# A change to a kernel

A Trainium2 kernel in raw Bass. Each change is traced through the code before it is run; then its result is given, and at the end why.

## The inputs

From the reference program:

~~~python
D_MODEL = 1024
BATCH = 1
SEQ = 1024
DEPTH = 1
D_MIX = 2 * D_MODEL
D_A = D_MIX // 2
D_B = D_MIX - D_A
A_GROUPS = 8
A_GROUP_DIM = D_A // A_GROUPS
A_CHUNK = 128
B_HEADS = 4
B_DK = D_B // 2 // B_HEADS
B_DV = D_B // B_HEADS
B_GATE_RANK = 16
B_GATE_TAU = 16.0
B_CHUNK = 64
D_IN = 3 * D_A + 2 * B_HEADS * B_DK + 2 * D_B + B_GATE_RANK
EPS = 1e-6
_first_inputs = first_inputs
_narrow_inputs = first_inputs
D_PLE = 256
M_HEADS = 4
M_HEAD_DIM = 128
M_WIDTH = M_HEADS * M_HEAD_DIM
M_CONV = 5
M_CHUNK = 64
N_GATE = 4 * M_HEADS
A_HEADS = 8
A_KV_HEADS = 2
A_HEAD_DIM = 64
A_WIDTH = A_HEADS * A_HEAD_DIM
A_KV_WIDTH = A_KV_HEADS * A_HEAD_DIM
A_GROUP = A_HEADS // A_KV_HEADS
WINDOW = 128
A_BLOCK = 128
MIX_WIDTH = M_WIDTH + A_WIDTH
IN_WIDTH = 4 * M_WIDTH + N_GATE + A_WIDTH + 2 * A_KV_WIDTH
D_FF = ((-(-8 * D_MODEL // 3) + 255) // 256) * 256
ALPHA = (2 * DEPTH) ** 0.25
BETA = (8 * DEPTH) ** -0.25
LN_EPS = 1e-5
MH_EPS = 1e-6
_first_inputs_2 = second_inputs
def setup_inputs(seed=0):
    out = dict(first_inputs(seed))
    for name, value in second_inputs(seed + 1).items():
        if name != "x":
            out[name + "_2"] = value
    for name, value in third_inputs(seed + 2).items():
        if name != "x":
            out[name + "_3"] = value
    return out
def setup_inputs(seed=0):
    import zlib
    import numpy as np
    out = dict(_drawn_inputs(seed))
    spreads = {}
    factors = {}
    for name, (base, spread) in spreads.items():
        noise = np.random.default_rng([zlib.crc32(name.encode()), seed]).standard_normal(out[name].shape)
        drawn = base * np.exp(spread * noise) if base else spread * noise
        out[name] = __import__('jax').numpy.asarray(drawn.astype(out[name].dtype))
    for name, factor in factors.items():
        out[name] = (out[name] * factor).astype(out[name].dtype)
    return out
~~~

## The kernel

This version passes the check below. Parts that the changes do not touch are left out, as marked.

~~~python
import math
from contextlib import ExitStack
import concourse.bass as bass
from concourse import mybir
P = 128
S = 1024
HALF = 512
DT = 8
F32 = mybir.dt.float32
F32R = mybir.dt.float32r
ACT = mybir.ActivationFunctionType
ALU = mybir.AluOpType
# ... lines 13 to 20 left out
PLACES = {}
class Phase:
    def __init__(self, nc, name, side="left"):
        self.nc, self.name, self.side, self.stack, self.sems = nc, name, side, ExitStack(), []
# ... lines 25 to 34 left out
    def sb(self, name, shape, dt=F32):
# ... lines 36 to 41 left out
        PLACES[got.name] = self.nc.sbuf_base - size if self.side == "left" else self.nc.sbuf_top
        return got
    def ps(self, name, shape, dt=F32):
        return self.stack.enter_context(self.nc.psum_tensor(f"{self.name}_{name}", shape, dt))
    def sem(self, name):
        self.sems.append(self.stack.enter_context(self.nc.semaphore(f"{self.name}_{name}")))
        return self.sems[-1]
# ... lines 49 to 53 left out
    def __init__(self, ph, name, KT, within=None, over=None):
# ... lines 55 to 62 left out
    def rows(self, k):
        return self.hi[:, k, :], self.lo[:, k, :]
class Ahead:
    def __init__(self, nc, ph, name, landed):
        self.tile, self.landed, self.count = ph.sb(name, [P, S]), landed, [16 * n for n in landed.used]
        self.raw = [self.tile[:, i * HALF:(i + 1) * HALF] for i in range(2)]
# ... lines 69 to 73 left out
    def wait(self, engine, i, count):
        engine.wait_ge(self.landed.sems[i], count[i])
class Landed:
    def __init__(self, ph):
        self.sems, self.used = [ph.sem(f"ahead_landed{i}") for i in range(2)], [0, 0]
def halves_of(w):
    return [w[:, i * HALF:(i + 1) * HALF] for i in range(2)]
# ... lines 81 to 83 left out
    for x, pair, k in blocks:
        nc.scalar.activation(pair.hi[:, k, :], x[:, k, :], ACT.Copy).then_inc(rounded, 1)
def split_low(nc, ve, blocks, rounded, split_done, done=0):
    for n, (x, pair, k) in enumerate(blocks):
# ... lines 88 to 90 left out
    def __init__(self, w, KT, rhs, NB, act=None, dve=None, late=None, pairs=False, pads=0):
        assert NB % 2 == 0 and NB >= 4
        self.w, self.KT, self.rhs, self.NB, self.J = w, KT, rhs, NB, NB // 2
        self.act, self.dve, self.late, self.pairs, self.pads = act, dve, late, pairs, pads
ASIDE_BLOCK = 10.9
def project_chain(nc, name, stages, splits=(), join=None, block_sum=None, lead_of=None, ahead=None, aside=None):
# ... lines 97 to 99 left out
    begin, acts, at, acted = [], [], 0, 0
# ... lines 101 to 107 left out
        raw = [ph.sb(f"raw{i}", [P, KT_MAX * P]) if ahead is None or i else ahead.tile for i in range(2)]
        fetched = list(ahead.count) if ahead is not None else None
        wh = [ph.sb(f"wh{i}", [P, KT_MAX * P], F32R) for i in range(2)]
        wl = [ph.sb(f"wl{i}", [P, KT_MAX * P], F32R) for i in range(2)]
        tmp = [ph.sb(f"tmp{i}", [P, S + 2 * pads]) for i in range(2)] if acted else [None] * 2
        conv = [ph.sb(f"conv{i}", [P, S]) for i in range(2)] if pads else [None] * 2
        space = ph.ps("space", [P, (2 if lead_of is None else 4) * S])
        acc = [space[:, i * S:(i + 1) * S] for i in range(2)]
# ... lines 116 to 123 left out
        rounded = ph.sem("rounded")
# ... lines 125 to 366 left out
                def _(pool):
                    weave(beside.sums(pool, nc.gpsimd))
            if join is not None:
                @block.gpsimd
                def _(pool):
                    pool.wait_ge(acc_ready, at)
                    join_blocks(nc.gpsimd, join, range(5, DT))
def join_blocks(engine, join, blocks):
    pair, x = join
# ... lines 376 to 390 left out
    return Stage(w, DT, rhs, NB, act=copy, dve=convolve, late=silu, pads=PAD)
def copy_stage(nc, w, rhs, NB, dst, func=ACT.Copy):
    return Stage(w, DT, rhs, NB, act=lambda n, acc, tmp: nc.scalar.activation(dst[:, n, :], acc[:], func))
def add_stage(nc, w, KT, rhs, NB, dst):
    return Stage(w, KT, rhs, NB, dve=lambda n, acc, tmp, conv: nc.vector.tensor_tensor(dst[:, n, :], dst[:, n, :], acc[:], ALU.add))
class Aside:
    def __init__(self, scalar=(), vector=None, tensor=None, sync=None):
        self.scalar, self.vector, self.tensor, self.sync = scalar, vector, tensor, sync
# ... lines 399 to 404 left out
        first = min(due, key=lambda i: (due[i], i))
# ... lines 406 to 408 left out
    def __init__(self, ph, name, pair, weights, takes, plan, slots=2, lead=8.0, ahead=None, fetched=False, after=None):
        self.nc, self.pair, self.weights, self.takes, self.plan, self.slots, self.lead = ph.nc, pair, weights, takes, plan, slots, lead
        self.ahead, self.first, self.next = ahead, list(ahead.count) if fetched else None, after
        self.raw = [ph.sb(f"{name}_raw{i}", [P, self.PIECE])[:] for i in range(2)] if ahead is None else ahead.raw
        self.wh = [ph.sb(f"{name}_wh{i}", [P, DT * P], F32R) for i in range(slots)]
        self.wl = [ph.sb(f"{name}_wl{i}", [P, DT * P], F32R) for i in range(slots)]
        self.acc = [ph.ps(f"{name}_acc{i}", [P, HALF]) for i in range(2)]
        self.landed = [ph.sem(f"{name}_landed{i}") for i in range(2)]
# ... lines 417 to 424 left out
        at = start + i * length / 4 - self.lead
# ... lines 426 to 430 left out
        for n, (b, i, cols) in enumerate(self.pieces()):
# ... lines 432 to 443 left out
        for n, (b, i, cols) in enumerate(self.pieces()):
# ... lines 445 to 458 left out
        for n, (b, i, cols) in enumerate(self.pieces()):
# ... lines 460 to 491 left out
    def __init__(self, ph, name, feed, taps_of, bias_of, out_of, before=None, slots=2):
        self.nc, self.feed, self.taps_of, self.bias_of, self.out_of, self.before, self.slots = ph.nc, feed, taps_of, bias_of, out_of, before, slots
        self.rows = [ph.sb(f"{name}_rows{i}", [P, S + 2 * PAD]) for i in range(slots)]
        self.padded = ph.sem(f"{name}_padded")
        self.tapped, self.smoothed = ph.sem(f"{name}_tapped"), ph.sem(f"{name}_smoothed")
        self.order = {}
# ... lines 498 to 511 left out
        for rows in self.rows:
# ... lines 513 to 551 left out
def out_projection(nc, name, w, mixes, x, block_sum, x_pair=None, ahead=None):
# ... lines 553 to 568 left out
    def __init__(self, nc, ph, name, consts, tables, banks, x, out, g, b, eps, centre_at, scale_at, scale_step, sums=None, free=(), sq=None, paired=True, second_at=0.0, rows=None, halves=(0, 1)):
        self.nc, self.consts, self.x, self.out, self.g, self.b, self.eps = nc, consts, x, out, g, b, eps
# ... lines 571 to 573 left out
        self.sums, self.free, self.second_at, self.halves = sums, free, second_at, halves
        self.sq = free[0].sq if free else sq or [ph.sb(f"{name}_sq{i}", [P, HALF]) for i in range(self.SQUARES)]
        self.rows = rows or [ph.sb(f"{name}_rows{h}", [DT // 2, P]) for h in range(2)]
        self.meaned = [ph.sem(f"{name}_meaned{h}") for h in range(2)]
        self.centred, self.squared, self.summed = (ph.sem(f"{name}_{what}") for what in ("centred", "squared", "summed"))
# ... lines 579 to 594 left out
        tile, before = self.sums
# ... lines 596 to 633 left out
        each = 2 if self.paired is not None else 1
# ... lines 635 to 687 left out
    def __init__(self, nc, ph, name, x, pair, at, step, ready, read=None):
        self.nc, self.x, self.pair, self.at, self.step, self.ready, self.read = nc, x, pair, at, step, ready, read
        self.rounded = ph.sem(f"{name}_rounded")
        self.low = [ph.sem(f"{name}_low{i}") for i in range(2)]
# ... lines 692 to 710 left out
    def wait(self, pe, h, k):
        pe.wait_ge(self.low[k % 2], DT // 2 * h + k // 2 + 1)
def norm_tables(nc, ph, consts, inside=None):
# ... lines 714 to 717 left out
    landed = ph.sem("tables_landed")
    def loads(sp):
        yield -41.0
        sp.dma_start(pick[:].rearrange("p a b -> p (a b)"), consts["pick_rows"]).then_inc(landed, 16)
        sp.dma_start(spread[:].rearrange("p a b -> p (a b)"), consts["spread_rows"]).then_inc(landed, 16)
    return (pick, spread, landed), loads
class Lead:
    def __init__(self, nc, ph, consts, bank, inside, x, pair, block_sum, g, b, first=None):
# ... lines 726 to 730 left out
        self.first, self.weights_at, self.wait = first, 12.6, self.split.wait
# ... lines 732 to 738 left out
    def sync(self, sp):
        return [self.table_loads(sp)] + ([self.first.loads(sp)] if self.first is not None else [])
# ... lines 741 to 750 left out
class Embedding:
    KT, AT, EACH = 2, 7.5, 3.7
    def __init__(self, nc, ph, bank, inside, w, source, base, pair):
        self.nc, self.bank, self.w, self.source, self.base, self.pair = nc, bank, w, source, base, pair
        C = self.KT * P
        self.raw = [inside(f"emb_raw{i}", [P, C], 3 * S + i * C) for i in range(2)]
        self.wh = [inside(f"emb_wh{i}", [P, C], 3 * S + (2 + i) * C, F32R) for i in range(2)]
        self.wl = [inside(f"emb_wl{i}", [P, C], 4 * S + i * C, F32R) for i in range(2)]
        self.p_landed, self.w_landed = [ph.sem(f"emb_p_landed{h}") for h in range(2)], [ph.sem(f"emb_w_landed{i}") for i in range(2)]
        self.p_high, self.p_low = ph.sem("emb_p_high"), ph.sem("emb_p_low")
        self.w_high, self.w_low = ph.sem("emb_w_high"), ph.sem("emb_w_low")
        self.ready, self.taken = [ph.sem(f"emb_ready{h}") for h in range(2)], [ph.sem(f"emb_taken{h}") for h in range(2)]
    def end(self):
        return self.AT + self.EACH * DT
# ... lines 765 to 840 left out
    def __init__(self, nc, name, KT, high, low):
        self.hi = nc.alloc_sbuf_tensor_at(f"{name}_hi", [P, KT, S], F32R, offset=high)
        self.lo = nc.alloc_sbuf_tensor_at(f"{name}_lo", [P, KT, S], F32R, offset=low)
# ... lines 844 to 872 left out
    def end(self, s, o):
        return self.at[self.pos[s, o] + 1]
# ... lines 875 to 898 left out
    def derived_at(self, n):
        if n < self.slots:
            return self.begin + self.step * n
        return max(self.plan.at[n - self.slots + 1] + 0.3, self.begin + self.step * n)
# ... lines 903 to 952 left out
class FastInputs:
    def __init__(self, nc, ph, plan, x, weights):
        self.nc, self.plan, self.weights = nc, plan, weights
        KQ = FAST_ROWS
# ... lines 957 to 969 left out
class FastLeadInputs:
# ... lines 971 to 988 left out
    def source(self, o, k):
        if o in ("B11", "B21"):
            return self.x[:, k if o == "B11" else FAST_ROWS + k, 0:HALF]
        return self.inputs.full[o][:, k]
# ... lines 993 to 1012 left out
    def lowering(self, o, ve):
        for k in range(FAST_ROWS):
# ... lines 1015 to 1026 left out
            if bias is None:
                done = self.nc.vector.tensor_tensor(self.inputs.low[o][:, k], self.source(o, k), high, ALU.subtract)
            else:
                done = self.nc.vector.scalar_tensor_tensor(out=self.inputs.low[o][:, k], in0=self.source(o, k), scalar=bias, in1=high,
# ... lines 1031 to 1077 left out
class FastHidden:
# ... lines 1079 to 1094 left out
    def loads(self, sp):
        for g in range(len(self.plan.blocks())):
# ... lines 1097 to 1099 left out
            source = self.hidden[g * P:(g + 1) * P, :].rearrange("p (h s) -> p h s", h=2)
# ... lines 1101 to 1113 left out
class FastProducts:
    BANKS = (0, 1, 6, 7, 4, 5, 2, 3)
    def __init__(self, nc, ph, plan, inputs, weights, hidden, space):
# ... lines 1117 to 1122 left out
    def bank(self, s, o):
        i = self.BANKS[self.plan.pos[s, o] % 8]
        return self.space[:, i * HALF:(i + 1) * HALF]
    def block(self, m):
        return self.space[:, m % 4 * S:(m % 4 + 1) * S]
    def ready(self, engine, s, o):
        engine.wait_ge(self.weights.used, self.plan.pos[s, o] + 1)
    def first(self, pe, lead_waits):
        for n, (s, o) in enumerate(self.plan.order[:self.plan.ups]):
            operand = FAST_INPUT[o]
            w, acc, high, low = n % self.weights.slots, self.bank(s, o), self.inputs.high[operand], self.inputs.low[operand]
            for k in range(FAST_ROWS):
# ... lines 1135 to 1144 left out
                wk = slice(k * P, (k + 1) * P)
# ... lines 1146 to 1149 left out
    def second(self, pe):
        for n in range(self.plan.ups, len(self.plan.order)):
# ... lines 1152 to 1162 left out
            for k in steps:
# ... lines 1164 to 1166 left out
                wk = slice((k - steps.start) * P, (k - steps.start + 1) * P)
# ... lines 1168 to 1173 left out
            last.then_inc(self.weights.used, 1)
    def adding(self, ve, out, first_ready):
# ... lines 1176 to 1192 left out
def fast_lead(nc, ph, inputs, space, consts, x, block_sum, g, scale_at, centre_at=(2.0, 7.0), banks=((0, 1), (4, 5), (6, 7)), step=1.0, halves=(0, 1)):
    def inside(label, shape, at, dt=F32):
        return nc.alloc_sbuf_tensor_at(f"{ph.name}_{label}", shape, dt, offset=PLACES[inputs.hi.name] + DT * 4 * HALF + 4 * at)
    tables, table_loads = norm_tables(nc, ph, consts, inside)
    bank = [space[:, i * HALF:(i + 1) * HALF] for i in range(8)]
    sq = [inside(f"sq{i}", [P, HALF], i * HALF) for i in range(RowNorm.SQUARES)]
    norm = RowNorm(nc, ph, "lead", consts, tables, tuple([bank[i] for i in pair] for pair in banks), x, x, g, None, 1e-5, centre_at, scale_at, step,
                   sums=(block_sum, None), sq=sq, halves=halves, rows=[inside(f"rows{h}", [DT // 2, P], 4 * S + HALF + (h + 1) * P) for h in range(2)])
# ... lines 1201 to 1208 stand in the diff
    def at(self, n):
        return self.begin + self.step * n
    def loads(self, sp, h):
        T = len(self.tiles)
        for n, rows in enumerate(self.sources):
# ... lines 1214 to 1219 stand in the diff
        for n in range(len(self.sources)):
            yield self.at(n) + 0.3 + 2 * self.each * (2 - h)
            sp.wait_ge(self.made, 4 * n + 2 + 2 * (1 - h))
            sp.dma_start(self.out[n][:, 2 * h:2 * h + 2, :], self.tiles[n % T][:, 2 * h:2 * h + 2, :]).then_inc(self.stored[n % T][h], 16)
    def sync(self, sp):
        return [self.loads(sp, 1), self.loads(sp, 0), self.stores(sp, 1), self.stores(sp, 0)]
    def wait(self, engine, count):
        T = len(self.tiles)
        for i in range(T):
            for sem in self.stored[i]:
                if i < count:
                    engine.wait_ge(sem, 16 * len(range(i, count, T)))
    def sums(self, engine, unit):
        T = len(self.tiles)
        for n in range(len(self.sources)):
            q11, q12, q21, q22 = (self.tiles[n % T][:, q, :] for q in range(4))
            yield self.at(n)
            engine.wait_ge(self.landed[n % T][1], 16 * (n // T) + 16)
            unit.tensor_tensor(q22, q21, q22, ALU.add).then_inc(self.made, 1)
            yield self.at(n) + self.each
            engine.wait_ge(self.landed[n % T][0], 16 * (n // T) + 16)
            engine.wait_ge(self.made, 4 * n + 1)
            unit.tensor_tensor(q21, q11, q21, ALU.subtract).then_inc(self.made, 1)
            yield self.at(n) + 2 * self.each
            engine.wait_ge(self.made, 4 * n + 2)
            unit.tensor_tensor(q11, q22, q11, ALU.subtract).then_inc(self.made, 1)
# ... lines 1246 to 1273 stand in the diff
        self.pairs, self.chunks = pairs, chunks
        self.order = [(s, o) for o in FAST_ORDER for s in range(self.OPEN)] + [(s, o) for s in range(self.OPEN, pairs) for o in FAST_ORDER]
        self.ups = len(self.order)
        self.order += [(pairs + FAST_ROWS * c + p, o) for c in range(chunks) for o in FAST_ORDER for p in range(FAST_ROWS)]
        self.pos = {step: n for n, step in enumerate(self.order)}
        self.at, at = [], 0.0
        for n in range(len(self.order)):
            at = max(at, starts.get(n, 0.0))
            self.at.append(at)
            at += self.ROW * FAST_ROWS
        self.at.append(at)
    def rows(self, s):
        return FAST_ROWS
    def chunk(self, s):
        return (s - self.pairs) // FAST_ROWS
    def end(self, s, o):
        return self.at[self.pos[s, o] + 1]
# ... lines 1291 to 1293 left out
class GatedPlan(SevenPlan):
    def __init__(self, pairs, sizes, starts):
# ... lines 1296 to 1307 left out
    def rows(self, s):
        return FAST_ROWS if s < self.pairs else self.sizes[self.chunk(s)] // 2
# ... lines 1310 to 1313 left out
class SevenWeights:
    RAW = 8
    def __init__(self, nc, ph, plan, source, slots, begin, step):
# ... lines 1317 to 1320 left out
        self.landed = [ph.sem(f"raw_landed{i}") for i in range(self.RAW)]
        self.high_done, self.low_done, self.used = (ph.sem(name) for name in ("high_done", "low_done", "used"))
    def derived_at(self, n):
        if n < self.slots:
            return self.begin + self.step * n
        return max(self.plan.at[n - self.slots + 1] + 0.3, self.begin + self.step * n)
    def loads(self, sp):
# ... lines 1328 to 1347 left out
class SevenChunks:
    def __init__(self, nc, ph, plan, inputs, kept, stored):
        self.nc, self.plan, self.inputs, self.kept, self.stored, self.used = nc, plan, inputs, kept, stored, inputs.weights.used
        self.landed = {o: ph.sem(f"chunk_landed_{o}") for o in FAST_PREPARED}
# ... lines 1352 to 1359 left out
    def loads(self, sp):
        for c, operand in self.order():
# ... lines 1362 to 1365 left out
            source = self.kept[operand][FAST_ROWS * c:FAST_ROWS * c + rows].rearrange("k p s -> p k s")
# ... lines 1367 to 1383 left out
    def __init__(self, summed, *args, **named):
        super().__init__(*args, **named)
        self.blocks_summed = summed
# ... lines 1387 to 1399 left out
    def __init__(self, nc, ph, plan, inputs, weights, space, tail=0):
        self.nc, self.plan, self.inputs, self.weights, self.space, self.tail = nc, plan, inputs, weights, space, tail
        self.read_by = {o: ph.sem(f"read_{o}") for o in FAST_ORDER}
    def round(self, n):
        return self.tail if n >= len(self.plan.order) - self.tail else 8
    def bank(self, s, o):
        n = self.plan.pos[s, o]
        i = self.BANKS[(n - self.round(n)) % 8]
        return self.space[:, i * HALF:(i + 1) * HALF]
    def ready(self, engine, s, o):
        engine.wait_ge(self.weights.used, self.plan.pos[s, o] + 1)
# ... lines 1411 to 1434 left out
    def __init__(self, nc, ph, plan, sources, quarter, slots, begin, step):
        super().__init__(nc, ph, plan, sources, slots, begin, step)
        self.quarter = quarter
        self.tile_landed = [ph.sem(f"tile_landed{i}") for i in range(self.TILES)]
# ... lines 1439 to 1441 left out
    def source(self, s, o):
        return super().source(s, o) if s < self.plan.pairs else self.tile(self.plan.pos[s, o])[1]
# ... lines 1444 to 1478 left out
    def __init__(self, nc, ph, tile, each, early):
        self.nc, self.tile, self.each, self.early, self.jobs = nc, tile, each, early, []
        self.landed, self.stored = ([ph.sem(f"side_{what}{h}") for h in range(2)] for what in ("landed", "stored"))
        self.made = ph.sem("side_made")
# ... lines 1483 to 1498 left out
    def sync(self, sp):
        return [self.loads(sp, False), self.loads(sp, True), self.stores(sp, False), self.stores(sp, True)]
    def wait(self, engine, jobs):
        for h in range(2):
            engine.wait_ge(self.stored[h], 16 * jobs)
# ... lines 1504 to 1516 left out
    def __init__(self, nc, ph, consts, tables, banks, x, out, g, source):
        super().__init__(nc, ph, "pre", consts, tables, (None,) + banks, x, out, g, None, 1e-6, (3.3, 13.6), (11.6, 21.4), 0.72, paired=False)
        self.source = source
        self.landed = [[ph.sem(f"x_landed{h}_{i}") for i in range(DT // 2)] for h in range(2)]
# ... lines 1521 to 1591 left out
            def _(pool):
                weave(split.lowering(pool, nc.gpsimd, 1))
# ... lines 1594 to 1908 left out
def linear_attention(nc, d, consts, cols, pair, logits, v, qk, ahead, after):
    with Phase(nc, "gla") as ph:
# ... lines 1911 to 1917 left out
        def gate(m):
# ... lines 1919 to 1928 left out
        with nc.Block() as block:
            @block.sync
            def _(sp):
                weave(feed.loads(sp))
            @block.tensor
            def _(pe):
                weave(feed.products(pe), gla.scores(pe), gla.products(pe), gla.turning_back(pe))
            @block.scalar
            def _(se):
                weave(feed.high(se), feed.taking(se), gla.exponentials(se), gla.turning(se), gla.sizes(se), gla.outputs(se))
            @block.vector
            def _(ve):
                def gating():
                    for m, b in enumerate(gates):
                        for half in range(2):
# ... lines 1944 to 1948 left out
                            nc.vector.tensor_tensor(attended(qk, m)[:, c], attended(qk, m)[:, c], tmp[:], ALU.mult).then_inc(gated, 1)
                weave(feed.low(ve), gla.arguments(ve), gla.deriving(ve), gla.masking(ve), gla.states(ve), gla.scaling(ve), gating())
def spatial_gates(nc, d, consts, cols, pair, qk, out, ahead, after):
    RING, TILE, G, T = 4, 5.6, 8, 4
    with Phase(nc, "sgu") as ph:
        raw = ahead.raw + [ph.sb(f"raw{i}", [P, HALF])[:] for i in range(2, RING)]
        first = list(ahead.count)
        wh, wl = ph.sb("wh", [P, DT, HALF], F32R), ph.sb("wl", [P, DT, HALF], F32R)
# ... lines 1957 to 1963 left out
        w_high, w_low, w_used = ph.sem("w_high"), ph.sem("w_low"), ph.sem("w_used")
        v_ready, gelu_done, measured = ph.sem("v_ready"), ph.sem("gelu_done"), ph.sem("measured")
# ... lines 1966 to 1975 left out
        streaming = done[-1]
# ... lines 1977 to 1980 left out
        def gate(m, func):
            def take(se, half, c, bank):
                if 2 * m + half >= 2:
                    se.wait_ge(gated, 2 * m + half - 1)
                return nc.scalar.activation(tmp[half][:], bank[:], func)
            return take
# ... lines 1987 to 1992 stand in the diff
                def weights():
                    for c in range(2 * DT):
                        if c < 2:
                            continue
                        yield -20.0 + c if c < RING else weight_at(c) - 4.0
                        if c >= RING:
                            sp.wait_ge(w_low, c - RING + 1)
                        half, k = c // DT, c % DT
                        sp.dma_start(raw[c % RING], w3[:, k, half * HALF:(half + 1) * HALF]).then_inc(w_landed[c % RING], 16)
                    for i in range(2):
                        yield weight_at(2 * DT - 1) + 2.0 + i
                        sp.wait_ge(w_low, max(range(i, 2 * DT, RING)) + 1)
                        ahead.fetch(sp, i, after[i])
                def small():
# ... lines 2007 to 2013 stand in the diff
                    for m in range(2 * DT):
                        half, n = m // DT, m % DT
                        for k in range(DT):
# ... lines 2017 to 2019 left out
                            if n == 0:
                                pe.wait_ge(w_low, DT * half + k + 1)
# ... lines 2022 to 2028 left out
                        last.then_inc(v_ready, 1)
                def sums():
# ... lines 2031 to 2053 left out
            def _(se):
                def weights():
                    for c in range(2 * DT):
                        yield weight_at(c)
                        if c < 2:
                            ahead.wait(se, c, first)
# ... lines 2060 to 2145 left out
def first_block(nc, d, consts, const_loads, cols, x, carry):
    gate = x
    with Phase(nc, "b1") as ph:
        h = ph.sb("h", [P, DT, S])
        pair = Pair(ph, "x", DT, within=h)
        ahead = Ahead(nc, ph, "ahead", consts["landed"])
        with Phase(nc, "b1l", side="right") as pl:
            logits = pl.sb("logits", [P, GLA_H, S])
# ... lines 2154 to 2166 stand in the diff
        raw = ahead.raw
        wh, wl = ph.sb("wh", [P, DT, NV], F32R), ph.sb("wl", [P, DT, NV], F32R)
        bank = [ph.ps(f"bank{i}", [P, HALF]) for i in range(8)]
# ... lines 2170 to 2173 left out
        norms, ready, ready_at, step, w_at, extra = norm_of(ph, tables, (mean, scale, total))
        w_landed = [ph.sem(f"w_landed{i}") for i in range(2)]
        wg_landed = ph.sem("wg_landed")
        w_high, w_low = ph.sem("w_high"), ph.sem("w_low")
        gate_read, gate_ready, gates_done = ph.sem("gate_read"), ph.sem("gate_ready"), ph.sem("gates_done")
        v_ready, v_taken = ph.sem("v_ready"), ph.sem("v_taken")
# ... lines 2180 to 2190 left out
        with nc.Block() as block:
            @block.sync
            def _(sp):
                def weights():
                    for k in range(DT):
# ... lines 2196 to 2198 left out
                        if k >= 2:
                            sp.wait_ge(w_low, k - 1)
                        sp.dma_start(raw[k % 2], w_v[:, k, :]).then_inc(w_landed[k % 2], 16)
                    for i in range(2):
                        yield w_at + 2.0 * DT + 3.0 + 2.0 * i
                        sp.wait_ge(w_low, DT - 1 + i)
# ... lines 2205 to 2207 left out
            def _(pool):
                def weights():
                    for k in range(DT):
                        yield w_at + 0.7 + 2.0 * k
                        pool.wait_ge(w_high, k + 1)
                        nc.gpsimd.tensor_tensor(wl[:, k, :], raw[k % 2], wh[:, k, :], ALU.subtract).then_inc(w_low, 1)
# ... lines 2214 to 2272 left out
            def _(ve):
                weave(*(n.centring(ve) for n in norms), *(n.inverses(ve) for n in norms), *(n.scaling(ve) for n in norms),
                      split.lowering(ve, nc.vector, 0), *(e(ve) for e in extra["vector"]), once(rows_at + 0.5, lambda: rows.vector(ve)))
# ... lines 2276 to 2479 left out
            def _(pool):
                for n in range(1, 2 * M_H):
                    halves.weigh(pool, n)
# ... lines 2483 to 2756 left out
            def _(pool):
                nc.gpsimd.memset(v[:, :, :, M_DH:], 1.0)
                pool.wait_ge(conv.smoothed, 1)
                halves.weigh(pool, 0)
# ... lines 2761 to 2953 left out
        def quarter(p, q):
            return {"C11": base[:, 2 * p, left], "C12": base[:, 2 * p, right], "C21": base[:, 2 * p + 1, left], "C22": base[:, 2 * p + 1, right]}[q]
# ... lines 2956 to 3005 left out
            def _(pe):
                weave(norm.means(pe), norm.picking(pe), norm.spreading(pe), first.products(pe), products.tensor(pe, lead_waits))
# ... lines 3008 to 3285 left out
            def _(sp):
                sp.dma_start(pick[:].rearrange("p a b -> p (a b)"), picks).then_inc(pick_landed, 16)
                sp.dma_start(spread[:].rearrange("p a b -> p (a b)"), spreads).then_inc(spread_landed, 16)
# ... lines 3289 to 3408 left out
    def end(self, u):
        return self.at[u] + self.step * (self.KT - 1) + 0.7
    def derived_at(self, u):
        return max(self.at[u] - 4.5, self.end(u - 2) + 0.2) if u >= 2 else self.at[u] - 4.5
# ... lines 3413 to 3994 left out
    def index(self, at):
        return [job[0] for job in self.jobs].index(at)
    def loads(self, sp):
        yield 0.0
        sp.dma_start(self.pick[:].rearrange("p a b c -> p (a b c)"), self.consts["pick_heads"]).then_inc(self.picks_landed, 16)
        sp.dma_start(self.spread[:].rearrange("p a b -> p (a b)"), self.consts["spread_heads"]).then_inc(self.picks_landed, 16)
# ... lines 4001 to 4330 left out
def third_feed_forward(nc, name, d, consts, cols, x, y, block_sum, sink):
    CHUNKS, PAIRS, ahead = FF3_CHUNKS, FF3_PAIRS, consts["sums_ahead"]
    plan = SevenPlan(PAIRS, CHUNKS, {0: 6.0, 8: 28.0})
    kept = {o: nc.dram_tensor(f"{name}_{o}", (PAIRS, P, HALF), F32, kind="Internal").ap() for o in FAST_PREPARED}
    plain = nc.dram_tensor(f"{name}_plain", (P, DT, S), F32, kind="Internal").ap()
    late_sums = nc.dram_tensor(f"{name}_sums", (PAIRS - SUMS_AHEAD, P, 4, HALF), F32, kind="Internal").ap()
# ... lines 4337 to 4398 left out
        def quarter(p, q):
            return {"C11": y[:, 2 * p, left], "C12": y[:, 2 * p, right], "C21": y[:, 2 * p + 1, left], "C22": y[:, 2 * p + 1, right]}[q]
# ... lines 4401 to 4465 left out
            def _(pe):
                weave(norm.means(pe), norm.picking(pe), norm.spreading(pe), products.tensor(pe, lead_waits), last.means(pe), last.picking(pe), last.spreading(pe))
# ... lines 4468 to 4632 left out
def left_first_projection(nc, name, w, mix, pair, x, block_sum, consts, g, ahead):
    KT, ROW, BEGIN = 4, 0.68, 3.0
# ... lines 4635 to 4637 left out
    def end(m):
        return BEGIN + ROW * KT * (m + 1)
# ... lines 4640 to 4658 left out
            def _(sp):
                def loads():
                    for n in range(1, DT):
                        yield -20.0 + n
                        sp.dma_start(raw[n], w[n]).then_inc(landed[n], 16)
                weave(loads(), table_loads(sp))
# ... lines 4665 to 4732 left out
def third_block(nc, d, consts, cols, x, base, block_sum, carry, sink):
    dram = {"g_gc": nc.dram_tensor("g_gc", (GATE_ROWS, S), F32, kind="Internal").ap(),
            "g_beta": nc.dram_tensor("g_beta", (GATE_ROWS, S), F32, kind="Internal").ap(),
            "g_end": nc.dram_tensor("g_end", (GATE_ROWS, DT), F32, kind="Internal").ap(),
            "g_heads": nc.dram_tensor("g_heads", (4 * G_H * P, S), F32, kind="Internal").ap()}
    dram["n_tables"] = nc.dram_tensor("n_tables", (8, GRID, RPB_R * GRID), F32, kind="Internal").ap()
# ... lines 4739 to 4812 left out
def build_program(nc, d, layers=(1, 2, 3)):
    with Phase(nc, "all") as ph:
# ... lines 4815 to 4827 left out
        consts["le3"] = squares[:, SQUARES.index("le"):SQUARES.index("le") + 1, :].broadcast_to([P, 8, P])
        with ExitStack() as carry:
            y = first_block(nc, d, consts, const_loads, cols, x, carry)
            with Phase(nc, "sum") as ps:
                block_sum = ps.sb("block_sum", [P, S])
                base = second_block(nc, d, consts, cols, x, y, block_sum, carry)
                third_block(nc, d, consts, cols, x, base, block_sum, carry, sink=d["outT"])
# ... lines 4835 to 4840 stand in the diff
def column(v):
    return v.reshape(-1, P).T
def causal_squares():
    import numpy as np
# ... lines 4845 to 4849 left out
def first_arrays(a):
    import numpy as np
    w = a["w_in"][0]
    cuts = np.cumsum([1024, 1024, 1024, 512, 512, 1024, 1024])
    au, av, ag, bq, bk, bv, bg, lr = np.split(w, cuts, axis=1)
    out = {"w_au": rows_weight(au), "w_agate": rows_weight(ag), "w_bgate": rows_weight(bg),
           "w_qk": rows_weight(w[:, 3072:4096]), "w_av": tokens_weight(av), "w_bv": tokens_weight(bv),
# ... lines 4857 to 4863 stand in the diff
def arrays_of(a, layers=(1, 2, 3)):
    import numpy as np
    out = {"xT": a["x"][0].T.reshape(DT, P, S).transpose(1, 0, 2).reshape(P, DT * S)}
    eye = np.eye(DT, dtype=np.float32)
    out["pick_rows"], out["spread_rows"] = np.tile(eye.reshape(1, DT * DT), (P, 1)), np.repeat(eye, P, axis=1)
# ... lines 4869 to 4901 left out
~~~

## The check

Each version is built for the chip and then run in the instruction-level simulator with its race detector on. The run must end, and the outputs must be finite and agree with the reference within bounds. A version can fail by a data race, a semaphore race, a deadlock, NaN or inf, wrong values, a read of memory that it has not written, or a refusal by the build. The simulator fills memory that was never written with NaN and refuses most reads of bytes that still belong to an earlier tile. The race detector takes semaphore waits and drains, with what follows from them, as order. Queue order serves between TensorE's matmuls and transposes, except in the row-tile case below; on another engine it does not order a compute instruction's write after an earlier compute instruction's read, whatever the distance. It also counts as data races, when nothing orders them, two engines on one PSUM bank and 32-partition quadrant, reads included; two matmuls from different row tiles of one tiling mode into one bank and quadrant; and two Pool instructions in which different Q7 cores both read or both write the same 16 partitions, the cores being counted from each operand's start partition. A wait on an engine's compute instruction covers its earlier compute instructions. Most reads of SBUF or PSUM bytes last written under another tensor's name are refused, padding included.

## Change 1, to the kernel above

~~~diff
--- before.py
+++ after.py
@@ -1201,8 +1201,8 @@
     return norm, table_loads, bank, inside
 class WeightSums:
     PLACE = {"S2": 0, "S4": 1, "S3": 2, "S1": 3}
-    def __init__(self, nc, ph, name, tiles, sources, out, stored, begin, step, each, before=4.5):
-        self.nc, self.tiles, self.sources, self.out, self.stored = nc, tiles, sources, out, stored
+    def __init__(self, nc, ph, name, tiles, sources, out, stored, begin, step, each, before=4.5, free=None):
+        self.nc, self.tiles, self.sources, self.out, self.stored, self.free = nc, tiles, sources, out, stored, free
         self.begin, self.step, self.each, self.before = begin, step, each, before
         self.landed = [[ph.sem(f"{name}_landed{i}{h}") for h in range(2)] for i in range(len(tiles))]
         self.made = ph.sem(f"{name}_made")
@@ -1214,6 +1214,8 @@
             yield self.at(n) - self.before + 2 * self.each * (1 - h)
             if n >= T:
                 sp.wait_ge(self.stored[n % T][h], 16 * (n // T))
+            elif self.free is not None:
+                self.free(sp)
             sp.dma_start(self.tiles[n % T][:, 2 * h:2 * h + 2, :], rows[h].rearrange("p (q s) -> p q s", q=2)).then_inc(self.landed[n % T][h], 16)
     def stores(self, sp, h):
         T = len(self.tiles)
@@ -1246,28 +1248,39 @@
             yield self.at(n) + 3 * self.each
             engine.wait_ge(self.made, 4 * n + 3)
             unit.tensor_tensor(q12, q12, q11, ALU.subtract).then_inc(self.made, 1)
+def first_rows(d, n):
+    return [d["w_out1"][2 * (n // 2 * 2 + i) + n % 2] for i in range(2)]
 def third_rows(d, s):
     if s < FF3_PAIRS:
         return [d["w1_3"][DT * (s // FAST_ROWS) + FAST_ROWS * i + s % FAST_ROWS] for i in range(2)]
     c, p = (s - FF3_PAIRS) // FAST_ROWS, s % FAST_ROWS
     return [d[f"w2_3_{c}"][2 * p + i] for i in range(2)]
 class SumsAhead:
-    TILES = 2
+    EARLY, TILES = 20, 2
     def __init__(self, nc, ph, d):
         self.nc = nc
         self.pairs = [*range(SUMS_AHEAD), *range(FF3_PAIRS, 2 * FF3_PAIRS)]
-        self.sources = [third_rows(d, s) for s in self.pairs]
-        self.out = nc.dram_tensor("sums_ahead", (len(self.pairs), P, 4, HALF), F32, kind="Internal").ap()
-        self.stored = [[ph.sem(f"sums_stored{i}{h}") for h in range(2)] for i in range(self.TILES)]
-    def work(self, ph):
-        tiles = [ph.sb(f"block{i}", [P, 4, HALF]) for i in range(self.TILES)]
-        return WeightSums(self.nc, ph, "ahead", [t[:] for t in tiles], self.sources, self.out, self.stored, 36.0, 6.8, 1.3)
+        self.sources = [first_rows(d, n) for n in range(DT)] + [third_rows(d, s) for s in self.pairs]
+        self.out = nc.dram_tensor("sums_ahead", (len(self.sources), P, 4, HALF), F32, kind="Internal").ap()
+        self.early_stored = [[ph.sem(f"early_stored{i}{h}") for h in range(2)] for i in range(self.TILES)]
+        self.late_stored = [[ph.sem(f"sums_stored{h}") for h in range(2)]]
+    def early(self, ph, tiles, begin, step, free):
+        return WeightSums(self.nc, ph, "early", tiles, self.sources[:self.EARLY], [self.out[n] for n in range(self.EARLY)], self.early_stored,
+                          begin, step, 1.3, free=free)
+    def late(self, ph, begin, step):
+        tile = ph.sb("block", [P, 4, HALF])
+        return WeightSums(self.nc, ph, "late", [tile[:]], self.sources[self.EARLY:], [self.out[n] for n in range(self.EARLY, len(self.sources))],
+                          self.late_stored, begin, step, 1.3)
     def wait(self, engine):
         for i in range(self.TILES):
-            for sem in self.stored[i]:
-                engine.wait_ge(sem, 16 * len(range(i, len(self.pairs), self.TILES)))
+            for sem in self.early_stored[i]:
+                engine.wait_ge(sem, 16 * len(range(i, self.EARLY, self.TILES)))
+        for sem in self.late_stored[0]:
+            engine.wait_ge(sem, 16 * (len(self.sources) - self.EARLY))
+    def first_sums(self, n, o):
+        return self.out[n][:, WeightSums.PLACE[o], :]
     def sums(self, s, o):
-        return self.out[self.pairs.index(s)][:, WeightSums.PLACE[o], :]
+        return self.out[DT + self.pairs.index(s)][:, WeightSums.PLACE[o], :]
 class SevenPlan:
     ROW, OPEN = 0.68, 4
     def __init__(self, pairs, chunks, starts):
@@ -1987,6 +2000,9 @@
         funcs = {"b": ACT.Silu, "u": ACT.Gelu, "a": ACT.Silu}
         source = {"b": d["w_bgate"], "u": d["w_au"], "a": d["w_agate"]}
         feed = Feed(ph, "feed", pair, [source[kind][n] for kind, n in order], [gate(m, funcs[kind]) for m, (kind, n) in enumerate(order)], plan)
+        blocks = nc.alloc_sbuf_tensor_at("sgu_blocks", [P, SumsAhead.TILES, 4, HALF], F32, offset=PLACES[wh.name])
+        sums_ahead = consts["sums_ahead"].early(ph, [blocks[:, i] for i in range(SumsAhead.TILES)], streaming + 10.0, 9.5,
+                                                lambda sp: sp.wait_ge(v_ready, 2 * DT))
         with nc.Block() as block:
             @block.sync
             def _(sp):
@@ -2007,7 +2023,11 @@
                     yield 1.0
                     sp.dma_start(ws[:].rearrange("p g t -> p (g t)"), d["w_sT"]).then_inc(ws_landed, 16)
                     sp.dma_start(shift[:].rearrange("p g t -> p (g t)"), d["b_s"].broadcast_to([P, G * P])).then_inc(bs_landed, 16)
-                weave(weights(), small(), feed.loads(sp))
+                weave(weights(), small(), feed.loads(sp), *sums_ahead.sync(sp))
+                sums_ahead.wait(sp, SumsAhead.EARLY)
+            @block.gpsimd
+            def _(pool):
+                weave(sums_ahead.sums(pool, nc.gpsimd))
             @block.tensor
             def _(pe):
                 def values():
@@ -2154,13 +2174,185 @@
             first_head(nc, d, consts, const_loads, cols, x, h, pair, logits, ahead, halves_of(d["w_qk"][0]))
             qk = ph.sb("qk", [P, DT, S])
             linear_attention(nc, d, consts, cols, pair, logits, x, qk, ahead, [d["w_av"][:, k * 2 * HALF:k * 2 * HALF + HALF] for k in range(2)])
-        spatial_gates(nc, d, consts, cols, pair, qk, gate, ahead, halves_of(d["w_out1a"][0]))
+        spatial_gates(nc, d, consts, cols, pair, qk, gate, ahead, [d["w_out1"][j][:, HALF:S] for j in range(2)])
         y = carry.enter_context(Phase(nc, "b1y", side="right")).sb("y", [P, DT, S])
-        mixes = [Pair(ph, "mixg", DT, within=gate, over=h), Pair(ph, "mixa", DT, within=qk, over=pair.hi)]
-        project_chain(nc, "b1_out", [copy_stage(nc, d["w_out1a"], mixes[0].rows, 8, y),
-                                     add_stage(nc, d["w_out1b"], DT, lambda k: mixes[1].rows(k // 2 + 4 * (k % 2)), 8, y)],
-                      splits=[(gate, mixes[0], DT), (qk, mixes[1], DT)], ahead=ahead, aside=consts["sums_ahead"])
+        seven_out(nc, d, consts, gate, qk, y, pair.hi, h, ahead)
     return y
+OUT_ORDER = ("A12", "A11", "S4", "S3", "S2", "S1", "A22")
+SUMMED = ("T3", "T1", "T2", "T4")
+class OutPlan:
+    ROW, BEGIN = 0.68, 1.5
+    def __init__(self):
+        self.order = [(p, j, o) for o in OUT_ORDER for p in range(FAST_ROWS) for j in range(2)]
+        self.pos = {item: n for n, item in enumerate(self.order)}
+        self.at = [self.BEGIN + self.ROW * FAST_ROWS * n for n in range(len(self.order) + 1)]
+    def pass_at(self, i):
+        return self.at[2 * FAST_ROWS * i]
+    def end(self, p, o):
+        return self.at[self.pos[p, 1, o] + 1]
+def seven_out(nc, d, consts, first, second, y, high_over, low_over, ahead):
+    RAW, SLOTS = 6, 5
+    left, right = slice(0, HALF), slice(HALF, S)
+    plan, sums_ahead = OutPlan(), consts["sums_ahead"]
+    fetched = list(ahead.count)
+    ITEMS = len(plan.order)
+    def source(p, j, o):
+        if o in FAST_SUMS:
+            return sums_ahead.first_sums(2 * p + j, o)
+        row = d["w_out1"][2 * (2 * p + (o == "A22")) + j]
+        return row[:, left] if o == "A11" else row[:, right]
+    def operand(o, k):
+        q = k // 2 + 4 * (k % 2)
+        return {"B11": first[:, k, left], "T2": first[:, k, left], "B12": first[:, k, right], "T1": first[:, k, right],
+                "B21": second[:, q, left], "T4": second[:, q, left], "B22": second[:, q, right], "T3": second[:, q, right]}[o]
+    with Phase(nc, "b1_out") as ph:
+        raw = ahead.raw + [ph.sb(f"raw{i}", [P, HALF])[:] for i in range(2, RAW)]
+        wh = [ph.sb(f"wh{i}", [P, HALF], F32R) for i in range(SLOTS)]
+        wl = [ph.sb(f"wl{i}", [P, HALF], F32R) for i in range(SLOTS)]
+        late = sums_ahead.late(ph, 22.0, 14.5)
+        hi = nc.alloc_sbuf_tensor_at("b1_out_hi", [P, 2, DT, HALF], F32R, offset=PLACES[high_over.name])
+        lo = nc.alloc_sbuf_tensor_at("b1_out_lo", [P, 2, DT, HALF], F32R, offset=PLACES[low_over.name])
+        space = ph.ps("space", [P, 4 * S])
+        landed = [ph.sem(f"landed{i}") for i in range(RAW)]
+        w_high, w_low, used = ph.sem("w_high"), ph.sem("w_low"), ph.sem("used")
+        rounded, lowered, summed = ph.sem("rounded"), ph.sem("lowered"), ph.sem("summed")
+        copied = {o: ph.sem(f"copied_{o}") for o in ("A12", "A11", "S4", "S3")}
+        added = {o: ph.sem(f"added_{o}") for o in ("A11", "S2", "S1", "A22")}
+        joined12, joined21 = ph.sem("joined12"), ph.sem("joined21")
+        def bank(p, o):
+            i = (FAST_ROWS * OUT_ORDER.index(o) + p) % 8
+            return space[:, i * HALF:(i + 1) * HALF]
+        def quarter(p, i, j):
+            return y[:, 2 * p + i, (left, right)[j]]
+        def ready(engine, p, o):
+            engine.wait_ge(used, plan.pos[p, 1, o] + 1)
+        def round_at(i, k):
+            if i == 0:
+                return 0.6 + 0.66 * k
+            return plan.pass_at(1) - 13.0 + 1.5 * k if i == 1 else plan.pass_at(i - 1) + 1.0 + 1.8 * k
+        def derived_at(n):
+            return max(-0.1 + 2.2 * n, plan.at[max(n - SLOTS + 1, 0)] + 0.3)
+        with nc.Block() as block:
+            @block.sync
+            def _(sp):
+                def weights():
+                    for n, (p, j, o) in enumerate(plan.order):
+                        if n < 2:
+                            continue
+                        if n >= RAW:
+                            yield derived_at(n - RAW) + 1.5
+                            sp.wait_ge(w_low, n - RAW + 1)
+                        else:
+                            yield -20.0 + n
+                        sp.dma_start(raw[n % RAW], source(p, j, o)).then_inc(landed[n % RAW], 16)
+                weave(weights(), *late.sync(sp))
+                late.wait(sp, len(late.sources))
+            @block.tensor
+            def _(pe):
+                for n, (p, j, o) in enumerate(plan.order):
+                    i, w, acc = OUT_ORDER.index(o), n % SLOTS, bank(p, o)
+                    pe.wait_ge(w_low, n + 1)
+                    if j == 0 and i >= 2:
+                        earlier = OUT_ORDER[i - 2]
+                        if earlier in copied:
+                            pe.wait_ge(copied[earlier], p + 1)
+                        if earlier in added:
+                            pe.wait_ge(added[earlier], p + 1)
+                    for kk in range(FAST_ROWS):
+                        k, wk = FAST_ROWS * j + kk, slice(kk * P, (kk + 1) * P)
+                        if p == 0:
+                            pe.wait_ge(lowered, DT * i + k + 1)
+                        nc.tensor.matmul(acc, wh[w][:, wk], hi[:, i % 2, k], start=(k == 0), stop=False)
+                        nc.tensor.matmul(acc, wh[w][:, wk], lo[:, i % 2, k], start=False, stop=False)
+                        last = nc.tensor.matmul(acc, wl[w][:, wk], hi[:, i % 2, k], start=False, stop=(k == DT - 1))
+                    last.then_inc(used, 1)
+            @block.scalar
+            def _(se):
+                def weights():
+                    for n in range(ITEMS):
+                        yield derived_at(n)
+                        if n < 2:
+                            ahead.wait(se, n, fetched)
+                        else:
+                            se.wait_ge(landed[n % RAW], 16 * (n // RAW) + (0 if n % RAW < 2 else 16))
+                        if n >= SLOTS:
+                            se.wait_ge(used, n - SLOTS + 1)
+                        nc.scalar.activation(wh[n % SLOTS][:], raw[n % RAW], ACT.Copy).then_inc(w_high, 1)
+                def operands():
+                    for i, o in enumerate(OUT_ORDER):
+                        name = FAST_INPUT[o]
+                        for k in range(DT):
+                            yield round_at(i, k)
+                            if i >= 2 and k == 0:
+                                se.wait_ge(used, 2 * FAST_ROWS * (i - 1))
+                            if name in SUMMED:
+                                se.wait_ge(summed, DT * SUMMED.index(name) + k + 1)
+                            nc.scalar.activation(hi[:, i % 2, k], operand(name, k), ACT.Copy).then_inc(rounded, 1)
+                def copies(o, i, j):
+                    for p in range(FAST_ROWS):
+                        yield plan.end(p, o) + 0.1
+                        ready(se, p, o)
+                        nc.scalar.activation(quarter(p, i, j), bank(p, o), ACT.Copy).then_inc(copied[o], 1)
+                weave(weights(), operands(), copies("A12", 0, 0), copies("A11", 1, 1), copies("S4", 0, 1), copies("S3", 1, 0))
+            @block.vector
+            def _(ve):
+                def weights():
+                    for n in range(ITEMS):
+                        yield derived_at(n) + 0.65
+                        ve.wait_ge(w_high, n + 1)
+                        nc.vector.tensor_tensor(wl[n % SLOTS][:], raw[n % RAW], wh[n % SLOTS][:], ALU.subtract).then_inc(w_low, 1)
+                def operands():
+                    for i, o in enumerate(OUT_ORDER):
+                        name = FAST_INPUT[o]
+                        for k in range(DT):
+                            yield round_at(i, k) + 0.7
+                            ve.wait_ge(rounded, DT * i + k + 1)
+                            nc.vector.tensor_tensor(lo[:, i % 2, k], operand(name, k), hi[:, i % 2, k], ALU.subtract).then_inc(lowered, 1)
+                def adding(o):
+                    for p in range(FAST_ROWS):
+                        yield plan.end(p, o) + 0.1
+                        acc, c11, c12, c21, c22 = bank(p, o), quarter(p, 0, 0), quarter(p, 0, 1), quarter(p, 1, 0), quarter(p, 1, 1)
+                        ready(ve, p, o)
+                        if o == "A11":
+                            ve.wait_ge(copied["A12"], p + 1)
+                            nc.vector.tensor_tensor(c11, c11, acc, ALU.add).then_inc(added[o], 1)
+                        elif o == "S2":
+                            ve.wait_ge(copied["A11"], p + 1)
+                            nc.vector.tensor_tensor(c22, c22, acc, ALU.add).then_inc(added[o], 1)
+                        elif o == "S1":
+                            ve.wait_ge(joined12, p + 1)
+                            ve.wait_ge(joined21, p + 1)
+                            nc.vector.tensor_tensor(c12, c12, acc, ALU.add)
+                            nc.vector.tensor_tensor(c22, c21, acc, ALU.add).then_inc(added[o], 1)
+                        else:
+                            ve.wait_ge(added["S1"], p + 1)
+                            nc.vector.tensor_tensor(c21, c21, acc, ALU.add).then_inc(added[o], 1)
+                weave(weights(), operands(), *(adding(o) for o in added))
+            @block.gpsimd
+            def _(pool):
+                def differences(name, at, out, a, less, ready_for):
+                    for k in range(DT):
+                        yield at + 1.5 * k
+                        ready_for(k)
+                        nc.gpsimd.tensor_tensor(operand(out, k), operand(a, k), operand(less, k),
+                                                ALU.add if name == "T2" else ALU.subtract).then_inc(summed, 1)
+                def third(k):
+                    pool.wait_ge(lowered, 2 * DT + k + 1)
+                def before(count):
+                    return lambda k: pool.wait_ge(summed, count * DT + k + 1)
+                def joining():
+                    for p in range(FAST_ROWS):
+                        yield plan.end(p, "S2") + 1.0
+                        pool.wait_ge(added["S2"], p + 1)
+                        pool.wait_ge(copied["S4"], p + 1)
+                        nc.gpsimd.tensor_tensor(quarter(p, 0, 1), quarter(p, 0, 1), quarter(p, 1, 1), ALU.add).then_inc(joined12, 1)
+                        yield plan.end(p, "S2") + 2.4
+                        pool.wait_ge(copied["S3"], p + 1)
+                        nc.gpsimd.tensor_tensor(quarter(p, 1, 0), quarter(p, 1, 0), quarter(p, 1, 1), ALU.add).then_inc(joined21, 1)
+                at = plan.pass_at(1) + 4.5
+                weave(differences("T3", at, "T3", "B22", "B12", third), differences("T1", at + 12.5, "T1", "B12", "B11", before(0)),
+                      differences("T2", at + 25.0, "T2", "T3", "B11", before(1)), differences("T4", at + 37.5, "T4", "B21", "T2", before(2)),
+                      joining(), late.sums(pool, nc.gpsimd))
 def head_stage(nc, name, consts, x, y, pair, norm_of, w_gates, ga, gb, w_v, v_take, rows_of, ahead, after, rows_late=15.0):
     R, NV = GATE_ROWS, HALF
     with Phase(nc, name) as ph:
@@ -4835,6 +5027,9 @@
 def rows_weight(w):
     K, N = w.shape
     return w.reshape(K // P, P, N // P, P).transpose(2, 1, 0, 3).reshape(N // P, P, K)
+def paired_weight(first, second):
+    import numpy as np
+    return np.stack([np.concatenate([w[:, :, j * HALF:(j + 1) * HALF] for w in (first, second)], axis=2) for j in range(2)], axis=1).reshape(2 * DT, P, S)
 def tokens_weight(w):
     K, N = w.shape
     return w.reshape(K // P, P, N).transpose(1, 0, 2).reshape(P, (K // P) * N)
@@ -4857,7 +5052,7 @@
            "w_lr": lr.reshape(DT, P, 16).transpose(1, 0, 2).reshape(1, P, DT * 16),
            "w_a2": a["w_a2"][0].reshape(16, 4, P).transpose(1, 0, 2),
            "w_sT": a["a_w_s"][0].transpose(2, 0, 1).reshape(P, 8 * P),
-           "b_s": a["a_b_s"].reshape(1, 8 * P), "w_out1a": rows_weight(a["w_out"][0][0:1024]), "w_out1b": rows_weight(a["w_out"][0][1024:])}
+           "b_s": a["a_b_s"].reshape(1, 8 * P), "w_out1": paired_weight(rows_weight(a["w_out"][0][0:1024]), rows_weight(a["w_out"][0][1024:]))}
     columns = {"pre_g": column(a["pre_norm_g"]), "post_g": column(a["post_norm_g"]), "b_a2": column(a["b_a2"]),
                "b_norm_g": column(a["b_norm_g"]), "a_ln_g": column(a["a_ln_g"]), "a_ln_b": column(a["a_ln_b"])}
     return out, columns, {}
~~~

### Trace

1. Hunks in order.
- `WeightSums.__init__`, `loads`: an optional `free(sp)` wait before the first load of each tile.
- `first_rows`, `SumsAhead`: DRAM `sums_ahead` gains 8 leading entries; work splits into `early` (20 sources, 2 tiles, `early_stored`) and `late` (1 tile `block`, `late_stored`).
- `spatial_gates`: `sgu_blocks` placed at `PLACES[wh.name]`, new sync streams, new Pool block; `free` waits on `v_ready`.
- `first_block`: prefetch becomes `w_out1[j][:, HALF:S]`; `project_chain` replaced by `seven_out`.
- `seven_out`: `raw` (6), `wh`/`wl` (5), `hi` over `pair.hi`, `lo` over `h`, 8 PSUM banks, `y` quarters, in-place Pool sums on `gate` and `qk`.
- Host: `paired_weight`, `w_out1` of shape [16, P, S].

2. `sgu_blocks` is 2·4·512·4 = 16384 bytes, equal to `wh` (8·512·4). Are readers of `wh` finished before the first load? `free` waits `v_ready >= 16`; the m loop runs 16 trips, each ending `last.then_inc(v_ready, 1)`. That covers all TensorE reads; the subtraction that reads `wh` precedes `w_low`, which TensorE waited on. Both halves of each tile are loaded before `sums` reads them (`landed[..][1]`, then `[0]`). Reloads wait `stored >= 16*(n//T)`. Closed.

3. Early sums: `wait(sp, 20)` asks 16·10 = 160 per semaphore; each tile half stores 10 times. Entries 0..7, read by `first_sums`, are therefore landed on SP before the block ends. Late: `late.wait` asks 16 times the source count on one tile, matching the stores. `SUMS_AHEAD` and `FF3_PAIRS` are left out, so the late count cannot be formed.

4. Weight ring, 56 items. Load n ≥ 6 waits `w_low >= n-5`, the subtraction of item n-6, which follows its ScalarE copy through `w_high`. Landed counts: n=2 needs 16; n=6 (slot 0, first DMA on `landed[0]`) needs 16·1+0 = 16; n=8 (slot 2, second) needs 32; n=55 (slot 1) needs 144, from n=7,13,…,55, nine loads. `wh[n%5]` waits `used >= n-4`; `wl` follows by `w_high`. The first two items are (0,0,A12), (0,1,A12): rows 0 and 1, right half, the prefetch named in `first_block`.

5. PSUM banks, with FAST_ROWS = 4 (`wk` covers 512 columns, k reaches DT-1 = 7): pass i uses banks 4(i%2)+p. Pass i waits on readers of pass i-2. A11's bank has two readers, the ScalarE copy into c22 and the VectorE add into c11:
`ready(ve, p, o)`, `ve.wait_ge(copied["A12"], p + 1)`, `tensor_tensor(c11, c11, acc)`.
`ready(se, p, o)`, `activation(quarter(p,1,1), bank(p,"A11"))`.
Both are released by the same count, `used >= pos[p,1,"A11"]+1` (10 for p=0, bank 4). Does anything order one after the other? VectorE waits on `copied["A12"]`, an earlier ScalarE instruction, not `copied["A11"]`. Both are placed at time `plan.end(p,"A11")+0.1`; for p=0, at[10] = 1.5+27.2 = 28.7, so 28.8.

6. Indirect order? `weave`'s body is largely left out; the printed `min(due, key=(due[i], i))` suggests time order. VectorE before 28.8 waits `w_high` for items with derived_at+0.65 < 28.8, that is ScalarE instructions placed before 28.15, and `rounded` for operands placed before 28.1. All precede the copy in ScalarE's queue, so the add is not after the copy. Conversely ScalarE before 28.8 waits on `used`, `landed`, `summed`. `used >= 10` depends on `w_low` 10 (VectorE at derived_at(9)+0.65 = 20.35) and `lowered` 16 (round_at(1,7)+0.7 = 23.26−13+10.5+0.7 = 21.46), both before the add. `landed` depends on SP loads, which wait for earlier `w_low`. `summed` is first waited in pass 2, examined next; those Pool instructions wait `lowered` only.

7. That `summed` path needs its names. `FAST_INPUT` is left out. `third(k)` waits `lowered >= 2*DT+k+1`, the lowering of pass i=2 (S4). T3 overwrites B22 in place, so the pass that takes plain B22 must come at or before that; this fits S4 taking B22, A12 taking B21 and A11 taking B11. Pass 2 then needs no `summed`. T3 is first needed at i=3, round_at = pass_at(2)+1 = 46.0, after 28.8. For p=0 ScalarE has no `summed` wait ahead of the copy, and step 6 stands: copy and add on bank 4 are unordered.

8. Both instructions read all 128 partitions of bank 4, from two engines. The Trainium skill, page "PSUM — Partial Sum Buffer", states that ScalarE and VectorE on one bank and quadrant collide even when both only read. The check counts this pair as a data race. It recurs for p=1..3 on banks 5..7. Other banks have one reading engine: A12, S4, S3 ScalarE; S2, S1, A22 VectorE, the two S1 reads on the same engine with `added` on the second.

9. Pool sums. T1 = B12−B11 into B12's place waits `before(0)`: `summed >= k+1`, T3(k), which read B12(k); closed. T2 writes B11(k) after `summed >= 8+k+1`, T1(k), its reader. T4 writes B21(k) after T2(k). Readers of B11 and B21 in passes 0–1 precede `lowered >= 17+k`. Times: T3 runs 27.76+1.5k, lowering of pass 2 at 24.96+1.8k; T3 ends at 38.26 before T1 begins at 40.26, so `summed` counts in SUMMED order. All operands start at partition 0.

10. `y` quarters. `joining` waits `added["S2"]`, `copied["S4"]`, then `copied["S3"]`. S1 waits both joins before writing c12 and c22, covering Pool's reads of c22. A22 writes c21 after `added["S1"]`, the instruction that read c21. c11 waits its copy. Each quarter is written under `y` before it is read.

11. `hi`/`lo`: 2·8·512·4 = 32768 bytes, the size of `h` and of `pair.hi`. The rewrite at pass i waits `used >= 8(i-1)`, all of pass i-2; VectorE's reads of `hi` precede that through `lowered`. TensorE waits `lowered` at p=0 and later p follow in queue. Float32r outputs from ScalarE and VectorE go to SBUF, and Pool touches no PSUM. The SBUF total cannot be formed from the printed lines. The new tiles take 4·2048 + 10·2048 + 8192 = 36864 bytes, against the removed chain's buffers.

12. Deadlock test at a middle trip: item 16 (0,0,S4) waits `copied["A12"]` 1, `added` not applicable, `lowered` 17. Rounding of pass 2 waits `used >= 8`, placed at 24.26; items up to 8 need weights derived by 15.3. No cycle here. Pass 3 waits `copied["A11"]` and `added["A11"]`, both reachable.

13. Weighing. The ring counts, Pool chain and overlays close on printed waits. The one open item is bank 4 read by ScalarE's A11 copy and VectorE's A11 add with no semaphore between them; the missing order is structural and holds on every schedule, and it is met early in `seven_out`. A refusal for space or semaphores would come earlier but is not shown by the printed lines. The forecast is a data race as a PSUM bank conflict.

Verdict before the run: it fails with a data race (chance of passing: 5 in 100).

### Result

The version failed with a data race.

~~~text
PsumBankConflict: PSUM bank conflict (core 0): DVE READ(b1_out_space) and the earlier Activation READ(b1_out_space) both use PSUM bank 4, partitions 0-31, and nothing orders them: the earlier instruction is Activation instruction #420 and engine DVE is only synchronized with Activation instructions through #418.
Prior Instruction I-6709 : ACT Activation wait:S[b1_out_used]>=10 out=[dt.float32@b1y_y_set+1536:[[8192, 128], [1, 512]]] in=[dt.float32@b1_out_space_set+2048:[[4096, 128], [1, 512]], 0, 1, 0] func=ActivationFunctionType.Copy  update:S[b1_out_copied_A11]++1
Current Instruction I-6999 : DVE TensorTensor wait:S[b1_out_copied_A12]>=1 out=[dt.float32@b1y_y_set:[[8192, 128], [1, 512]]] in=[dt.float32@b1y_y_set:[[8192, 128], [1, 512]], dt.float32@b1_out_space_set+2048:[[4096, 128], [1, 512]]] op=AluOpType.add  update:S[b1_out_added_A11]++1
~~~

## Trying a fix

Step 5 found this fault: I-6709 and I-6999 are its A11 copy and A11 add, reading bank 4 at p=0. The add's `copied["A12"]` wait brings DVE only through Activation #418; the copy is #420. Adding `copied["A11"]` orders every p.

~~~diff
--- before.py
+++ after.py
@@ -2316,4 +2316,5 @@
                         if o == "A11":
                             ve.wait_ge(copied["A12"], p + 1)
+                            ve.wait_ge(copied["A11"], p + 1)
                             nc.vector.tensor_tensor(c11, c11, acc, ALU.add).then_inc(added[o], 1)
                         elif o == "S2":
~~~

The add now starts after the copy of the same bank, for all four p, and TensorE still waits for both before S3 reuses it. The copy needs only `used`, and the first `summed` wait is placed at about 46.0, after the last A11 copy at 45.1, so no cycle is expected. No space, semaphore or count changes. A fault in left-out lines, or one hidden behind this early stop, remains the risk. Chance of passing: 85 in 100.

The patched version passed the check.

The run confirms that the added wait clears the reported conflict and that no other fault shows; the patched version was not run on a chip. It is a cure at p = 0 to 3, giving up only the overlap of the two reads. The try ties #418 to the `copied["A12"]` wait, but that copy is placed at 7.04; by the printed times #418 is likely the rounding at 27.86, reached through `rounded`. The 46.0 rests on the left-out `FAST_INPUT`.

## Why change 1 failed

The deciding rule is on the page "PSUM — Partial Sum Buffer" of the Trainium skill: two engines must not use one bank and quadrant at once, even when both only read. Before the change, the printed `copy_stage` and `add_stage` each gave a product one reader, so no such pair arose there.

A chip would be harmed too (not run): by the same page, overlapping reads raise `PSUM_COLLISION` and mostly return wrong data.

The trace in hindsight. The forecast of the trace was right. Step 5 found the pair on bank 4, steps 6 and 7 excluded an indirect order, and step 8 supplied the rule.

Step 12 is only loosely worded in "items up to 8 need weights derived by 15.3". The wait `used >= 8` needs items 0 to 7, and 15.3 is derived_at(7), so the number is right; item 8 is not needed, and derived_at(8) = −0.1 + 2.2·8 = 17.5.

Step 2 assumed that `w_low` follows the read of `wh`, in left-out lines. Its argument for the tile reloads also has a gap: the store behind `stored[..][1]` waits only for `made >= 4 * n + 2`, while the third Pool instruction still reads q22. The reload of that half is safe because SP first issues the store of the other half, which waits for `made >= 4 * n + 4`; that order rests on the printed times and on the left-out body of `weave`. Step 5 inferred FAST_ROWS = 4, which the bank and the count 10 confirm. Step 6 guessed the order in `weave`, and step 7 guessed `FAST_INPUT`. By that guess the words of step 6 that "`summed` is first waited in pass 2" are wrong: pass 2 takes plain B22, and the first such wait is in pass 3, as step 7 then says. The conclusion of step 6 does not change. The message confirms only that the pair is unordered; the pass of the patched version is consistent with these guesses but tests none of them alone.

The build accepted the kernel, which settles the space doubt of steps 11 and 13.

To carry over. When a change lets two engines access one PSUM bank and quadrant, even as two readers such as a ScalarE copy and a VectorE add, check that one access is ordered after the other. A wait that counts the other access or a later compute instruction of its engine does this, and so does a chain of such waits through other engines. A shared wait on the matmul's semaphore releases both together and orders nothing between them.
